# A change to a kernel

A Trainium2 kernel in raw Bass. Each change is traced through the code before it is run; then its result is given, and at the end why.

## The inputs

From the reference program:

~~~python
D_MODEL = 1024
BATCH = 1
SEQ = 256
DEPTH = 2
CTX_LEN = 256
GRID_W = 64
HEAD_DIM = 64
ROPE_THETA = 10000.0
EPS = 1e-6
NEG_INF = -1e30
D_FF = 2816
N_BRANCH = 4
BRANCH_W = 256
WA_Q_HEADS = 4
WA_KV_HEADS = 2
WA_WINDOW = 128
WA_BLOCK = 128
NA_HEADS = 4
NA_ROWS = 8
NA_COLS = 16
NA_QCOLS = 16
NA_KCOLS = 32
GA_Q_HEADS = 4
GA_KV_HEADS = 2
GA_BLOCK = 128
SSM_HEADS = 4
SSM_HEAD_DIM = 64
SSM_GROUPS = 2
SSM_STATE = 128
SSM_CONV = 5
SSM_CHUNK = 128
SSM_INNER = SSM_HEADS * SSM_HEAD_DIM
SSM_CONV_CH = SSM_INNER + 2 * SSM_GROUPS * SSM_STATE
IN_SIZES = (WA_Q_HEADS * HEAD_DIM, WA_KV_HEADS * HEAD_DIM, WA_KV_HEADS * HEAD_DIM,
            NA_HEADS * HEAD_DIM, NA_HEADS * HEAD_DIM, NA_HEADS * HEAD_DIM,
            GA_Q_HEADS * HEAD_DIM, GA_KV_HEADS * HEAD_DIM, GA_KV_HEADS * HEAD_DIM,
            SSM_INNER, SSM_CONV_CH, 2 * SSM_HEADS,
            N_BRANCH * D_MODEL)
kernel_name = 'hybrid_flow_backbone'
~~~

The reference program's inputs, by name, type and shape:

~~~text
x: float32 [1, 256, 1024]
c: float32 [1, 1024]
ctx: float32 [1, 256, 1024]
c_ctx: float32 [1024]
w_mod: float32 [2, 1024, 9216]
b_mod: float32 [2, 9216]
norm_ffn1: float32 [2, 1024]
ffn1_w_gate: float32 [2, 1024, 2816]
ffn1_w_up: float32 [2, 1024, 2816]
ffn1_w_down: float32 [2, 2816, 1024]
norm_mix: float32 [2, 1024]
w_in: float32 [2, 1024, 6920]
b_gate: float32 [2, 4096]
attn_sink: float32 [2, 4]
na_rpb: float32 [2, 4, 15, 31]
qk_norm_q: float32 [2, 64]
qk_norm_k: float32 [2, 64]
ssm_conv_w: float32 [2, 5, 768]
ssm_conv_b: float32 [2, 768]
ssm_dt_bias: float32 [2, 2, 4]
ssm_a_log: float32 [2, 2, 4]
ssm_d: float32 [2, 4]
ssm_norm: float32 [2, 256]
w_branch: float32 [2, 4, 256, 1024]
w_out: float32 [2, 1024, 1024]
norm_ffn2: float32 [2, 1024]
ffn2_w_gate: float32 [2, 1024, 2816]
ffn2_w_up: float32 [2, 1024, 2816]
ffn2_w_down: float32 [2, 2816, 1024]
final_norm: float32 [1024]
~~~

## The kernel

This version passes the check below. Parts that the changes do not touch are left out, as marked.

~~~python
from contextlib import ExitStack
import numpy as np
import concourse.bass as bass
from concourse import mybir
F32 = mybir.dt.float32
F32R = mybir.dt.float32r
ALU = mybir.AluOpType
ACT = mybir.ActivationFunctionType
AX_X = mybir.AxisListType.X
P = 128
LAYERS = 2
D = 1024
DC = D // P
LAT, CTX = 256, 256
TOK = LAT + CTX
FF = 2816
HD = 64
EPS = 1e-6
NEG = -1e30
BIG = 8.0
SCALE = HD ** -0.5
GRID_W, NA_ROWS, NA_COLS = 64, 8, 16
ROWS = LAT // GRID_W
CONV = 5
DT_COL = 2816
GATE_COL = DT_COL + 8
MOD_CHUNKS = 9 * DC
AQ, AK, AV, BQ, BK, BV, CQ, CK, CV, Z, XS, SB_, SC_ = 0, 2, 3, 4, 6, 8, 10, 12, 13, 14, 16, 18, 20
IN_CHUNKS = 22
QCHUNKS = [AQ, AQ + 1, BQ, BQ + 1, CQ, CQ + 1, Z, Z + 1]
KCHUNKS = [c for c in range(IN_CHUNKS) if c not in QCHUNKS]
VCHUNKS = [AV, BV, BV + 1, CV]
NORMED = [CQ, CQ + 1, CK]
ROTATED = [CQ, CQ + 1, CK, AQ, AQ + 1, AK]
SWAPPED = [AK, CK]
IN_ORDER = [XS, XS + 1, SB_, SB_ + 1, SC_, SC_ + 1, CQ, CQ + 1, CK, AQ, AQ + 1, AK, AV, BV, BV + 1, CV,
            Z, Z + 1, BQ, BQ + 1, BK, BK + 1]
PREP = {0: [("conv", 0)], 1: [("conv", 1)], 2: [("conv", 2)], 3: [("conv", 3)], 4: [("conv", 4)], 5: [("conv", 5)],
# ... lines 39 to 42 left out
V_BMOD, V_NORM, V_BGATE = 0, 72, 96
V_CONVW, V_CONVB, V_SNORM, V_QG, V_KG, V_FIN = 0, 30, 36, 38, 39, 40
PACK2 = 48
CONST_COLS = {}
# ... lines 47 to 52 left out
CONSTS = _at
FIRST_CONSTS = CONST_COLS["ones"][1]
def constants():
    c = np.zeros((P, CONSTS), np.float32)
    def put(name, a):
        lo, hi = CONST_COLS[name]
        c[:a.shape[0], lo:hi] = a
# ... lines 60 to 78 left out
    put("wmask", np.concatenate([np.where(np.abs(t * P + p - k) <= 128, 0.0, NEG) for t in range(2)], 1).astype(np.float32))
    qc, kc = p % GRID_W, k % GRID_W
    start = np.clip(qc - NA_COLS // 2, 0, GRID_W - NA_COLS)
    ok = (kc >= start) & (kc < start + NA_COLS)
    put("nvalid", np.where(ok, BIG, 0.0).astype(np.float32))
    put("nneg", np.where(ok, 0.0, NEG).astype(np.float32))
    pos = np.arange(LAT)
    axes = np.stack([pos // GRID_W, pos % GRID_W], 0).astype(np.float32)
    inv = (np.float32(1.0) / (np.float32(10000.0) ** (np.arange(HD // 4, dtype=np.float32) * np.float32(4.0) / np.float32(HD)))).astype(np.float32)
    ang = np.zeros((P, LAT), np.float32)
# ... lines 89 to 97 left out
class Signal:
    def __init__(self, nc, ctx, name, values, by=1):
        self.sem = ctx.enter_context(nc.semaphore(name))
        self.name, self.values, self.by, self.count = name, values, by, 0
    def done(self, ins, step=None):
        ins.then_inc(self.sem, self.by)
        self.count += self.by
        self.values[self.name, step] = self.count
    def mark(self, step):
        self.values[self.name, step] = self.count
    def wait(self, eng, step):
        eng.wait_ge(self.sem, self.values.get((self.name, step), self.by))
class Unit:
    def __init__(self, kind, rows, dmas):
        self.kind, self.rows, self.dmas = kind, rows, dmas
SLOTS = 4
SLOT_ROWS = 10
PARTS = [(0, 8), (8, 8), (16, 6)]
MOD_FIRST = 16
MOD_AT = {(0, 1, 0): (0, 16, 1), (0, 1, 1): (0, 32, 1), (0, 1, 2): (0, 48, 2),
          (0, 2, 0): (1, 0, 1), (0, 2, 1): (1, 16, 1), (0, 2, 2): (1, 32, 1),
          (1, 1, 0): (1, 44, 1), (1, 1, 2): (1, 60, 1)}
PORTIONS = {(0, "in"): (0, 2 * DC, (0,), ()), (0, "gate"): (2 * DC, 3 * DC, (), (0,)), (0, "rest"): (3 * DC, 9 * DC, (1, 2), (1, 2)),
# ... lines 121 to 123 left out
    def stage(name, n, kind, rows, dmas=1):
        first[name] = len(units)
        units.extend(Unit(kind, rows, dmas) for _ in range(n))
# ... lines 127 to 149 left out
def build(nc, values, x, c, ctx_tokens, c_ctx, w_mod, b_mod, norm_ffn1, ffn1_w_gate, ffn1_w_up, ffn1_w_down,
          norm_mix, w_in, b_gate, attn_sink, na_rpb, qk_norm_q, qk_norm_k, ssm_conv_w, ssm_conv_b, ssm_dt_bias,
          ssm_a_log, ssm_d, ssm_norm, w_branch, w_out, norm_ffn2, ffn2_w_gate, ffn2_w_up, ffn2_w_down, final_norm,
          consts, out):
# ... lines 154 to 156 left out
    with ExitStack() as ctx:
        def sb(name, shape, dt=F32, where=ctx):
            return where.enter_context(nc.sbuf_tensor(name, shape, dt))
        def signal(name, by=1):
            return Signal(nc, ctx, name, values, by)
        X = sb("X", [P, DC, TOK])
# ... lines 163 to 203 left out
        with ExitStack() as region:
            Q = sb("Q", [P, 8, TOK], F32, region)
            with ExitStack() as mixer:
                K = sb("K", [P, 14, TOK], F32, mixer)
# ... lines 208 to 219 left out
        bias_rows = nc.dram_tensor("bias_rows", (LAYERS, 4, 2 * ROWS - 1, GRID_W, P), F32, kind="Internal").ap()
        mod_rows = nc.dram_tensor("mod_rows", (LAYERS, 2, 4, MOD_CHUNKS * P), F32, kind="Internal").ap()
        bank = [ctx.enter_context(nc.psum_tensor(f"bank{b}", [P, TOK], F32)) for b in range(8)]
        def const(name):
            lo, hi = CONST_COLS[name]
            return cst[:, lo:hi]
        def chunk(c):
            return Q[:, QCHUNKS.index(c)] if c in QCHUNKS else K[:, KCHUNKS.index(c)]
        loaded = [ctx.enter_context(nc.semaphore(f"loaded{s}")) for s in range(SLOTS)]
        unit_done = ctx.enter_context(nc.semaphore("unit_done"))
        hi_made = ctx.enter_context(nc.semaphore("hi_made"))
        lo_made = ctx.enter_context(nc.semaphore("lo_made"))
        silu_done = ctx.enter_context(nc.semaphore("silu_done"))
        inner_made = ctx.enter_context(nc.semaphore("inner_made"))
        inner_hi_made = ctx.enter_context(nc.semaphore("inner_hi_made"))
        inner_lo_made = ctx.enter_context(nc.semaphore("inner_lo_made"))
        added = ctx.enter_context(nc.semaphore("added"))
        gate_done = ctx.enter_context(nc.semaphore("gate_done"))
        gated = ctx.enter_context(nc.semaphore("gated"))
        branch_added = ctx.enter_context(nc.semaphore("branch_added"))
        mod_copied = ctx.enter_context(nc.semaphore("mod_copied"))
        mod_stored = ctx.enter_context(nc.semaphore("mod_stored"))
        mod_loads = signal("mod_loads", 16)
        mod_turned = signal("mod_turned")
        start_loads = signal("start_loads", 16)
        const_loads = signal("const_loads", 16)
        cond_loads = signal("cond_loads", 16)
        pack_loads = signal("pack_loads", 16)
        layer_loads = signal("layer_loads", 16)
        bias_loads = signal("bias_loads", 16)
        rows_written = signal("rows_written", 16)
        out_stored = signal("out_stored", 16)
        pe_start = signal("pe_start")
# ... lines 253 to 304 left out
        def attention_tasks(last_layer):
            return [(br, h, st, qt) for br in range(3) for h in range(4) for st in range(1 if last_layer else 2) for qt in range(2)]
        SOURCES = (2, 3, 0, 1)
        def first_part(last_layer, t):
            per = 1 if last_layer else 2
            return t // per if t % per == 0 else None
        def second_part(last_layer, t):
            per = 1 if last_layer else 2
            return t // per if t % per == per - 1 else None
        def spread_head(slot):
            return slot // 5 if slot is not None and slot % 5 == 0 and slot < 20 else None
        def source_step(slot):
            if slot is None or slot < 0 or slot >= 20 or slot % 5 == 0:
                return None
            h, i = slot // 5, slot % 5 - 1
            return 4 * h + i, h, SOURCES[i]
        def behind(slot, lag):
            return None if slot is None else slot - lag
        def value_column(br, h):
            return (h // 2 * HD, P + h * HD, 3 * P + h // 2 * HD)[br]
        def dve_link(dve, ins):
            dve_chain.done(ins, dve_chain.count)
            dve.wait_ge(dve_chain.sem, dve_chain.count)
        def act_link(act, ins):
            act_chain.done(ins, act_chain.count)
            act.wait_ge(act_chain.sem, act_chain.count)
        block = ctx.enter_context(nc.Block())
        def tokens(l, name):
            return LAT if l == LAYERS - 1 and name in ("q", "merge", "ffn2") else TOK
        def in_tokens(l, c):
            return tokens(l, "q") if c in QCHUNKS or c >= SC_ else TOK
        def streams(n):
            return range(n // LAT)
# ... lines 338 to 350 left out
        COND_AT = 256 + 2 * PACK2
        def start_chunks(i):
            return range(2 * i, 2 * i + 2)
        TURN_AT = 5
        def next_norm(l, name):
            if name == (1, 2):
                return (l, "mix"), TOK
            if name == "out":
                return (l, 2), tokens(l, "ffn2")
            if name == (2, 2):
                return ((l + 1, 1), TOK) if l + 1 < LAYERS else (("final", 0), LAT)
            return None, 0
        n_roots = {next_norm(l, name)[0]: 3 * l + i for l in range(LAYERS) for i, name in enumerate([(1, 2), "out", (2, 2)])}
        def next_modulation(l, name, d):
            if (l, name, d) == (0, (1, 0), 0):
                return [(0, "gate")]
            if name == (1, 2) and d == TURN_AT:
                return [(l, "rest")]
            return [(l + 1, "in")] if name == (2, 2) and d == TURN_AT and l + 1 < LAYERS else []
        @block.sync
        def _(sp):
            def columns(w, l, col, rows=None, row0=0):
                v = w[l].rearrange("(c p) n -> p c n", p=P)
                if rows is not None:
                    v = v[:, row0:row0 + rows, :]
                return v[:, :, bass.ds(col, P)]
            def load(u, i, per, *sources):
                unit = units[u]
                if u >= SLOTS or not isinstance(i, int):
                    old = units[u - SLOTS + per[0]]
                    if old.kind == "mod":
                        sp.wait_ge(unit_done, u - SLOTS + 1 + i * per[0])
                    else:
                        sp.wait_ge(lo_made, old.product - per[1] + 1 + i * per[1])
                for rows, src in sources:
                    sp.dma_start(raw[unit.slot][:, rows[0]:rows[1], :], src).then_inc(loaded[unit.slot], 16)
            def stage(u0, n, source):
                for j in range(SLOTS):
                    load(u0 + j, 0, (0, 0), *source(j))
                turns = (n - SLOTS) // SLOTS
                if turns > 0:
                    with sp.Fori(1, turns + 1) as i:
                        for j in range(SLOTS):
                            load(u0 + j, i, (SLOTS, SLOTS), *source(i * SLOTS + j))
                for j in range(SLOTS * (turns + 1), n):
                    load(u0 + j, 0, (0, 0), *source(j))
            cond_loads.done(sp.dma_start(cond_in[0:DC, :], c.rearrange("a (r c) -> (a r) c", c=P)))
            cond_loads.done(sp.dma_start(cond_in[DC:2 * DC, :], c_ctx.rearrange("(r c) -> r c", c=P)), "all")
            for l in range(LAYERS):
                if l == 0:
                    stage(first["mod"], MOD_FIRST, lambda j: [((0, DC), columns(w_mod, 0, j * P))])
                for ffn in (1, 2):
                    wg, wu, wd = ffn_weights[ffn]
                    if ffn == 2:
# ... lines 405 to 407 left out
                        def merge_unit(k, d, i):
                            load(u0 + k, i, (SLOTS, SLOTS) if not isinstance(i, int) else (0, 0),
                                 ((0, DC), columns(w_in, l, GATE_COL + k * D + d * P)),
                                 ((DC, DC + 2), w_branch[l, k].rearrange("(c p) n -> p c n", p=P)[:, :, bass.ds(d * P, P)]))
                        for k in range(4):
                            merge_unit(k, 0, 0)
# ... lines 414 to 422 left out
                        def turn_loads(i, per):
                            for j in range(4):
                                for q in range(ahead):
                                    load(u0 + step * j + q, i, per, ((0, DC), columns(
                                        w_mod, extra[0], i * (4 * ahead * P) + (extra[1] + ahead * j + q) * P)))
                                load(u0 + step * j + step - 1, i, per,
                                     ((0, DC), columns((wg, wu)[j % 2], l, i * (2 * P) + (c0 + j // 2) * P)))
# ... lines 430 to 437 left out
        def split_hi(act, n, i=0, per=(0, 0)):
            if n >= len(product_units):
                return
            unit = units[product_units[n]]
            act.wait_ge(loaded[unit.slot], unit.loaded + i * (16 * unit.dmas * per[0] // SLOTS))
            if n >= 2:
                act.wait_ge(unit_done, product_units[n - 2] + 1 + i * per[0])
            act.activation(w_hi[n % 2][:, 0:unit.rows, :], raw[unit.slot][:, 0:unit.rows, :], ACT.Copy).then_inc(hi_made, 1)
        def split_lo(dve, n, i=0, per=(0, 0)):
            if n >= len(product_units):
                return
            unit = units[product_units[n]]
            dve.wait_ge(hi_made, n + 1 + i * per[1])
            dve.tensor_tensor(w_lo[n % 2][:, 0:unit.rows, :], raw[unit.slot][:, 0:unit.rows, :],
                              w_hi[n % 2][:, 0:unit.rows, :].bitcast(F32), ALU.subtract).then_inc(lo_made, 1)
        def turns(eng, n_turns, body):
            body(0)
            if n_turns > 2:
                with eng.Fori(1, n_turns - 1) as i:
                    body(i)
            if n_turns > 1:
                body(n_turns - 1)
        def at(u0, j, i, step=1):
            j = step * j + step - 1
            return (u0 + 4 * step * i + j, 0, (0, 0)) if isinstance(i, int) else (u0 + j, i, (4 * step, 4))
        def step_of(l, ffn, part):
            return 1 + MOD_AT[l, ffn, part][2] if (l, ffn, part) in MOD_AT else 1
# ... lines 465 to 470 left out
        portion_fours = {(0, "in"): MOD_FIRST // 4, (0, "gate"): mod_first[0, 1, 1], (0, "rest"): mod_first[0, 2, 0],
                         (1, "in"): mod_first[1, 1, 0], (1, "rest"): mod_first["end"]}
        @block.tensor
        def _(pe):
            def product(u, i, per, psum, rows, rhs, before=None, row0=0, signal_it=True):
# ... lines 476 to 487 left out
            def first_pair(a, b, n, key, between=None):
                for u, i, per in (a, b):
                    pe.wait_ge(lo_made, units[u].product + 1 + i * per[1])
                for step in range(DC + 2):
                    for which, ((u, _, _), k) in enumerate(((a, step), (b, step - 2))):
                        if not 0 <= k < DC:
                            continue
                        if which == 0:
                            h_made.wait(pe, (*key, k))
                        s = units[u].product % 2
                        psum, hi, lo = bank[which][:, 0:n], h_hi[:, k, 0:n], h_lo[:, k, 0:n]
                        pe.matmul(psum, w_hi[s][:, k, :], hi, start=(k == 0), stop=False)
                        pe.matmul(psum, w_hi[s][:, k, :], lo, start=False, stop=False)
                        mm = pe.matmul(psum, w_lo[s][:, k, :], hi, start=False, stop=(k == DC - 1))
                        if k == DC - 1:
                            mm.then_inc(unit_done, 1)
                            if which == 0 and between:
                                between()
            def h_rhs(n):
                return lambda k: (h_hi[:, k, 0:n], h_lo[:, k, 0:n])
            def sum_square(key, n, k):
                squares.wait(pe, (key, k))
                mm = pe.matmul(bank[6][:, 0:n], const("ones"), wa[:, k % 2, 0:n], start=(k == 0), stop=(k == DC - 1))
                sums.done(mm, (key, k))
            def modulation(u, i, per, j, m):
                unit = units[u]
                pe.wait_ge(loaded[unit.slot], unit.loaded + i * (16 * per[0] // SLOTS))
                if j == 0 and m is not None:
                    pe.wait_ge(mod_copied, m)
                for k in range(DC):
                    rows = slice(32 * (k % 4), 32 * (k % 4) + 32)
                    mm = pe.matmul(bank[7][rows, j * P:(j + 1) * P], cact[:, k, :], raw[unit.slot][:, k, :],
                                   start=(k < 4), stop=(k >= 4))
                mm.then_inc(unit_done, 1)
            def turn_modulation(l, portion):
                mod_loads.wait(pe, (l, portion))
                r0, r1, _, _ = PORTIONS[l, portion]
                n = r1 - r0
                pe.wait_ge(mod_copied, portion_fours[l, portion])
                for s in range(2):
                    for j in range(4):
                        mm = pe.matmul(bank[7][:, s * MOD_CHUNKS + r0:s * MOD_CHUNKS + r1], scores_flat[0:n, (4 * s + j) * P:(4 * s + j + 1) * P],
                                       const("ident")[0:n, 0:n], start=(j == 0), stop=(j == 3))
                mod_turned.done(mm, (l, portion))
# ... lines 532 to 559 left out
            def between(l, name, d):
                key, n = next_norm(l, name)
                if key and d > 0:
                    sum_square(key, n, d - 1)
                for args in next_modulation(l, name, d):
                    turn_modulation(*args)
                if key and d == DC - 1:
                    sum_square(key, n, d)
            def down(l, ffn, part, n):
                u0, a0 = first["down", l, ffn, part], add_first[l, (ffn, part)]
                rows = PARTS[part][1]
                last = inner_first[l, ffn, part] + rows
                for d in range(DC):
                    if a0 + d >= 2:
                        pe.wait_ge(added, a0 + d - 1)
                    product(u0 + d, 0, (0, 0), bank[4 + d % 2][:, 0:n], rows, lambda k: (inner_hi[:, k, 0:n], inner_lo[:, k, 0:n]),
                            (lambda k: pe.wait_ge(inner_lo_made, last - rows + k + 1)) if d == 0 else None)
                    between(l, (ffn, part), d)
            def prepare(l, step, i):
# ... lines 579 to 625 left out
                elif step == "cum":
                    prepared.wait(pe, (l, "tok", 0))
                    act_prepared.wait(pe, (l, "swap", 0))
                    for st in range(2):
                        n_mm = 0
                        for j in range(2):
                            for src, tri in ((tokf, "trif"), (tokb, "trib")):
                                strip = const(tri)[:, P - j * P:P - j * P + LAT]
                                mm = pe.matmul(bank[5][0:8, st * LAT:(st + 1) * LAT], src[:, 2 * st + j, :], strip,
                                               start=(n_mm == 0), stop=(n_mm == 3))
                                n_mm += 1
                elif step == "tot":
                    prepared.wait(pe, (l, "x", 0))
                    for j in range(2):
                        mm = pe.matmul(bank[6][:, 0:8], const("ones"), tok[:, 2 + j, 8:16], start=(j == 0), stop=(j == 1))
                elif step == "cumtok":
                    prepared.wait(pe, (l, "cum", 0))
                    for t in range(4):
                        mm = pe.transpose(bank[4][:, t * 8:t * 8 + 8], dt_t[:, t * P:(t + 1) * P], const("ident")[0:8, 0:8])
                else:
                    return
                prep_done.done(mm, (l, step, i))
            cond_loads.wait(pe, "all")
            const_loads.wait(pe, "first")
            pe_start.done(pe.transpose(bank[0][:, COND_AT:COND_AT + 2 * DC], cond_in[:, :], const("ident")[0:2 * DC, 0:2 * DC]), "cond")
            def turn_packs():
                start_loads.wait(pe, "all")
                for l in range(LAYERS):
                    pe.transpose(bank[0][:, l * P:(l + 1) * P], pack1[:, l, :], const("ident"))
                for l in range(LAYERS):
                    mm = pe.transpose(bank[0][:, 256 + l * PACK2:256 + (l + 1) * PACK2], pack2[:, l, :], const("ident")[0:PACK2, 0:PACK2])
                pe_start.done(mm, "packs")
            for l in range(LAYERS):
                last_layer = l == LAYERS - 1
                if l == 0:
                    cond_ready.wait(pe, "c")
                    cleared.wait(pe, "all")
                    for i in range(MOD_FIRST // 4):
                        for j in range(4):
                            modulation(*at(first["mod"], j, i), j, i or None)
                        if i == 1:
                            turn_packs()
                        for k in start_chunks(i):
                            if k == 0:
                                pack_loads.wait(pe, "all")
                            if k >= 3:
                                start_copied.wait(pe, ("x", k - 3))
                            for t in range(4):
                                mm = pe.transpose(bank[1 + k % 3][:, t * P:(t + 1) * P], x_in[:, t, k * P:(k + 1) * P], const("ident"))
                            pe_start.done(mm, ("x", k))
                            if k > 0:
                                sum_square((0, 1), TOK, k - 1)
                    sum_square((0, 1), TOK, DC - 1)
                    turn_modulation(0, "in")
                for part in range(len(PARTS)):
                    up(l, 1, part, TOK)
                    down(l, 1, part, TOK)
                u0 = first["in", l]
                for pos, c in enumerate(IN_ORDER):
                    if pos >= 4:
                        projected.wait(pe, (l, IN_ORDER[pos - 4]))
                    if pos == 0:
                        pe.wait_ge(inner_made, inner_first[l, 1, 2] + PARTS[2][1])
                        first_pair((u0, 0, (0, 0)), (u0 + 1, 0, (0, 0)), TOK, (l, "mix"))
                    if pos >= 2:
                        product(u0 + pos, 0, (0, 0), bank[pos % 4][:, 0:in_tokens(l, c)], DC, h_rhs(in_tokens(l, c)))
                    for step, i in PREP.get(pos, ()):
                        prepare(l, step, i)
                tasks = attention_tasks(last_layer)
                n_tasks = len(tasks)
                n = tokens(l, "q")
                def mix(job):
                    br, h, st, _ = tasks[2 * job]
                    if job >= 1:
                        y_stored.wait(pe, (l, job - 1))
                    turned_copied.wait(pe, (l, 2 * job + 1))
                    row = HD * (h % 2)
                    v0 = value_column(br, h)
                    tiles = range(4) if st == 0 else range(2, 4)
                    for t in tiles:
                        mm = pe.matmul(bank[4][row:row + HD, 0:LAT], v_tok[:, t, v0:v0 + HD], turned_probs[job % 2][:, t, :],
                                       start=(t == tiles[0]), stop=(t == tiles[-1]))
                    mixed.done(mm, (l, job))
                def spread_sums(h, r):
                    if h > 0 or r > 0:
                        spread.wait(pe, (l, h - 1 + r, 1 - r))
                    mm = pe.matmul(bank[6][:, :], const("sel")[0:8, (4 * r + h) * P:(4 * r + h + 1) * P], dt_t[:, :],
                                   start=True, stop=True)
                    cum_spread.done(mm, (l, h, r))
                for t in range(n_tasks + 5):
                    head = spread_head(first_part(last_layer, t))
                    if t == 0:
                        projected.wait(pe, (l, IN_ORDER[-1]))
                        act_prepared.wait(pe, (l, "swap", 0))
                        prepared.wait(pe, (l, "cumtok", 0))
                    if head is not None:
                        spread_sums(head, 0)
                    if t < n_tasks:
                        br, h, st, qt = tasks[t]
                        if t >= 2:
                            exped.wait(pe, (l, t - 2))
                        row = HD * (h % 2)
                        q = chunk((AQ, BQ, CQ)[br] + h // 2)[row:row + HD, st * LAT + qt * P:st * LAT + (qt + 1) * P]
                        if br == 1:
                            k = chunk(BK + h // 2)
                        elif h // 2 == h % 2:
                            k = chunk((AK, None, CK)[br])
                        else:
                            k = k_swap[:, br // 2]
                        keys = slice(0, TOK) if st == 0 else slice(LAT, TOK)
                        mm = pe.matmul(bank[t % 2][:, 0:TOK - keys.start], q, k[row:row + HD, keys], start=True, stop=True)
                        scored.done(mm, (l, t))
                    if 2 <= t < n_tasks + 2:
                        s = t - 2
                        if s >= 2:
                            turned_copied.wait(pe, (l, s - 2))
                        normalised.wait(pe, (l, s))
                        for kt in range(4 if tasks[s][2] == 0 else 2):
                            mm = pe.transpose(bank[2 + s % 2][:, kt * P:(kt + 1) * P], probs[:, s % 2, kt * P:(kt + 1) * P], const("ident"))
                        turned.done(mm, (l, s))
                    if t % 2 == 0 and 0 <= (t - 4) // 2 < n_tasks // 2:
                        mix((t - 4) // 2)
                    slot = second_part(last_layer, t)
                    head = spread_head(slot)
                    if head is not None:
# ... lines 751 to 761 left out
                    if found:
# ... lines 763 to 766 left out
                        weighed.wait(pe, (l, step))
                        row = HD * (h % 2)
                        mm = pe.matmul(bank[7][row:row + HD, 0:nn], x_tok[:, s, h * HD:(h + 1) * HD], weighed_by[step % 2][:, 0:nn],
                                       start=(step % 4 == 0), stop=(step % 4 == 3))
                        ssm_done.done(mm, (l, step))
# ... lines 772 to 814 left out
        def _(act):
            def square(key, n, k):
                if k >= 2:
                    sums.wait(act, (key, k - 2))
                squares.done(act.activation(wa[:, k % 2, 0:n], X[:, k, 0:n], ACT.Square), (key, k))
            def root(key, psum_signal, step, psum, dst, scale):
                psum_signal.wait(act, step)
                roots.done(act.activation(dst, psum, ACT.Sqrt, bias=eps_col[0:psum.shape[0], 0:1], scale=scale), key)
            def norm_block(l, which, n, mod_i):
                root((l, which), sums, ((l, which), DC - 1), bank[6][:, 0:n], rstd[:, 0:n], 1.0 / D)
                vectors.wait(act, (l, "in" if mod_i == 0 else "rest"))
                for k in range(DC):
                    normed.wait(act, (l, which, k))
                    for st in streams(n):
                        cols = slice(st * LAT, (st + 1) * LAT)
                        ins = act.activation(h_hi[:, k, cols], wa[:, k % 2, cols], ACT.Identity,
                                             bias=mod[:, 3 * mod_i * DC + k, st:st + 1])
                    h_hi_made.done(ins, (l, which, k))
            def up(l, ffn, part, n):
# ... lines 834 to 836 left out
                def body(i):
                    straight = isinstance(i, int)
                    for j in range(4):
# ... lines 840 to 850 left out
                        if j % 2 == 1:
                            act.wait_ge(inner_made, i * 2 + (c + 1))
                            act.activation(inner_hi[:, bass.ds(i * 2 + j // 2, 1), 0:n], wb[:, (j // 2) % 2:(j // 2) % 2 + 1, 0:n],
                                           ACT.Copy).then_inc(inner_hi_made, 1)
                turns(act, PARTS[part][1] // 2, body)
            def copy_modulation(done, m):
                act.wait_ge(unit_done, done)
                if not (isinstance(m, int) and m == 0):
                    act.wait_ge(mod_stored, m * 32)
                act.activation(mod_row[:, :], bank[7][:, :], ACT.Copy).then_inc(mod_copied, 1)
            def block_splits(l, name, u0):
                key, n = next_norm(l, name)
                for d in range(DC):
                    if key and d == 0:
                        act.activation(early_root[:, n_roots[key]:n_roots[key] + 1], eps_col[:, 0:1], ACT.Sqrt)
                    split_hi(act, units[u0].product + d + 2)
                    if key:
                        act.wait_ge(added, add_first[l, name] + d + 1)
                        square(key, n, d)
            def prepare(l, step, i):
# ... lines 871 to 892 left out
                elif step == "dt":
# ... lines 894 to 899 left out
                    soft.done(act.activation(da_t[:, :], dt_t[:, :], ACT.Ln, bias=const("ones")[0:8, 0:1]), (l, "dt"))
            const_loads.done(act.dma_start(cst[:, 0:FIRST_CONSTS], consts[:, 0:FIRST_CONSTS]), "first")
            pack_loads.done(act.dma_start(x_in[:, 0:2, :], x[0].rearrange("(t p) d -> p t d", p=P)))
            pack_loads.done(act.dma_start(x_in[:, 2:4, :], ctx_tokens[0].rearrange("(t p) d -> p t d", p=P)), "all")
            start_loads.done(act.dma_start(pack1[0:MOD_CHUNKS, :, :], b_mod.rearrange("l (r c) -> r l c", c=P)))
            for n, w in enumerate((norm_ffn1, norm_mix, norm_ffn2)):
# ... lines 906 to 917 left out
            for l in range(LAYERS):
                start_loads.done(act.dma_start(pack2[V_FIN:V_FIN + DC, l, :], final_norm.rearrange("(r c) -> r c", c=P)))
            start_loads.mark("all")
            cleared.wait(act, "all")
            pe_start.wait(act, "cond")
            for st in range(2):
                cond_ready.done(act.activation(cact[:, :, st], bank[0][:, COND_AT + st * DC:COND_AT + (st + 1) * DC], ACT.Silu), "c")
            for l in range(LAYERS):
                last_layer = l == LAYERS - 1
                if l == 0:
                    for i in range(MOD_FIRST // 4):
# ... lines 929 to 934 left out
                        for k in start_chunks(i):
# ... lines 936 to 938 left out
                            square((0, 1), TOK, k)
                    const_loads.done(act.dma_start(cst[:, FIRST_CONSTS:CONSTS], consts[:, FIRST_CONSTS:CONSTS]), "all")
                    for s in range(2):
                        split_hi(act, s)
# ... lines 943 to 950 left out
                for pos, c in enumerate(IN_ORDER):
                    n = in_tokens(l, c)
                    split_hi(act, units[u0 + pos].product + 2)
                    act.wait_ge(unit_done, u0 + pos + 1)
                    src = bank[pos % 4][:, 0:n]
                    if XS <= c < XS + 6:
                        i = c - XS
                        if i >= 2:
                            convolved.wait(act, (l, i - 2))
                        else:
                            pads_cleared.wait(act, l)
                        ins = act.activation(padded[i % 2][:, 0:n // LAT, 2:2 + LAT], src.rearrange("p (s t) -> p s t", t=LAT), ACT.Copy)
                    else:
                        ins = act.activation(chunk(c)[:, 0:n], src, ACT.Silu if c in (Z, Z + 1) else ACT.Copy)
                    projected.done(ins, (l, c))
                    for step, i in PREP.get(pos, ()):
# ... lines 967 to 970 left out
                def store_y(job):
                    br, h, st, _ = tasks[2 * job]
                    row = HD * (h % 2)
                    mixed.wait(act, (l, job))
                    y_stored.done(act.activation(chunk((AQ, BQ, CQ)[br] + h // 2)[row:row + HD, st * LAT:(st + 1) * LAT],
                                                 bank[4][row:row + HD, 0:LAT], ACT.Copy), (l, job))
                def copy_spread(h, r):
                    cum_spread.wait(act, (l, h, r))
                    if h > 0:
                        decay_arg.wait(act, (l, 4 * h - 1, r))
                    spread.done(act.activation(wa[:, r, :], bank[6][:, :], ACT.Copy), (l, h, r))
# ... lines 982 to 1045 left out
                def merge_turn(d):
                    straight = isinstance(d, int)
                    for k in range(4):
                        _, ii, per = at(u0, k, d)
                        split_hi(act, n0 + k + 2 + (4 * d if straight else 0), ii, per)
                        act.wait_ge(unit_done, u0 + k + 1 + d * 4)
                        if not (straight and d == 0 and k < 2):
                            act.wait_ge(gated, d * 4 + (g0 + k - 1))
                        act.activation(wa[:, k % 2, 0:n], bank[k][:, 0:n], ACT.Sigmoid,
                                       bias=vec1[:, l, bass.ds(d + (V_BGATE + k * DC), 1)]).then_inc(gate_done, 1)
                turns(act, DC, merge_turn)
                for k in range(DC):
# ... lines 1058 to 1074 left out
        def _(dve):
            def link(ins):
                dve_link(dve, ins)
            def split_h(key, n, source, k):
                h_hi_made.wait(dve, (*key, k))
                h_made.done(dve.tensor_tensor(h_lo[:, k, 0:n], source, h_hi[:, k, 0:n].bitcast(F32), ALU.subtract), (*key, k))
# ... lines 1081 to 1104 left out
            def up(l, ffn, part, n):
# ... lines 1106 to 1108 left out
                def body(i):
                    straight = isinstance(i, int)
                    for j in range(4):
# ... lines 1112 to 1121 left out
                        if j % 2 == 1:
                            dve.wait_ge(inner_hi_made, i * 2 + (c + 1))
                            at_chunk = bass.ds(i * 2 + j // 2, 1)
                            dve.tensor_tensor(inner_lo[:, at_chunk, 0:n], wb[:, b:b + 1, 0:n],
                                              inner_hi[:, at_chunk, 0:n].bitcast(F32), ALU.subtract).then_inc(inner_lo_made, 1)
                turns(dve, PARTS[part][1] // 2, body)
            def add_block(l, name, u0, n, gate_i):
                for d in range(DC):
                    split_lo(dve, units[u0 + d].product + 2)
                    for args in next_modulation(l, name, d):
                        modulation_vectors(*args)
                    dve.wait_ge(unit_done, u0 + d + 1)
                    for st in streams(n):
                        cols = slice(st * LAT, (st + 1) * LAT)
                        ins = dve.scalar_tensor_tensor(out=X[:, d, cols], in0=bank[4 + d % 2][:, cols], scalar=gatev[:, gate_i, d, st:st + 1],
                                                       in1=X[:, d, cols], op0=ALU.mult, op1=ALU.add)
                    ins.then_inc(added, 1)
# ... lines 1139 to 1155 left out
            def prepare(l, step, i):
                if step in ("v", "rope", "x", "tok", "cum", "tot", "cumtok"):
                    prep_done.wait(dve, (l, step, i))
                if step == "conv":
# ... lines 1160 to 1164 left out
                    for j in range(CONV):
                        src = padded[i % 2][:, 0:nn // LAT, j:j + LAT]
                        w = vec2[:, l, V_CONVW + 6 * j + i:V_CONVW + 6 * j + i + 1]
                        if j == 0:
                            ins = dve.tensor_scalar(acc, src, w, None, ALU.mult)
                        else:
                            ins = dve.scalar_tensor_tensor(out=acc, in0=src, scalar=w, in1=acc, op0=ALU.mult, op1=ALU.add)
                        if j < CONV - 1:
                            link(ins)
# ... lines 1174 to 1209 left out
                elif step == "cumtok":
# ... lines 1211 to 1213 left out
                    prepared.done(ins, (l, "cumtok", 0))
            start_loads.wait(dve, "all")
            for l in range(LAYERS):
                for g in range(2):
# ... lines 1218 to 1222 left out
            for l in range(LAYERS):
# ... lines 1224 to 1320 left out
                y_made.wait(dve, (l, 7))
                u0 = first["merge", l]
                n0, g0 = units[u0].product, l * 4 * DC
                def merge_turn(d):
                    straight = isinstance(d, int)
                    for k in range(4):
                        _, ii, per = at(u0, k, d)
                        split_lo(dve, n0 + k + 2 + (4 * d if straight else 0), ii, per)
                        dve.wait_ge(unit_done, u0 + k + 1 + d * 4)
                        dve.wait_ge(gate_done, d * 4 + (g0 + k + 1))
                        merged = Q[:, bass.ds(d, 1), 0:nq]
                        work = wb[:, k % 2:k % 2 + 1, 0:nq]
                        branch = bank[4 + k][:, 0:nq].unsqueeze(1)
                        gate = wa[:, k % 2:k % 2 + 1, 0:nq]
                        if k == 1 and not (straight and d == 0):
                            dve.wait_ge(branch_added, d * 3 + 3 * l * DC)
                        dve.tensor_tensor(merged if k == 0 else work, gate, branch, ALU.mult).then_inc(gated, 1)
                        if k > 0:
                            dve.wait_ge(gated, d * 4 + (g0 + k + 1))
                            if k > 1:
                                dve.wait_ge(branch_added, d * 3 + (3 * l * DC + k - 1))
                            dve.tensor_tensor(merged, merged, work, ALU.add).then_inc(branch_added, 1)
                turns(dve, DC, merge_turn)
                for k in range(DC):
                    split_h((l, "merged"), nq, Q[:, k, 0:nq], k)
                add_block(l, "out", first["out", l], nq, 1)
                n = tokens(l, "ffn2")
                norm_block(l, 2, n, 2)
                for part in range(len(PARTS)):
                    up(l, 2, part, n)
                    add_block(l, (2, part), first["down", l, 2, part], n, 2)
            roots.wait(dve, "final")
            link(dve.reciprocal(rstd[:, 0:LAT], rstd[:, 0:LAT]))
            for k in range(DC):
                normed.done(dve.scalar_tensor_tensor(out=X[:, k, 0:LAT], in0=X[:, k, 0:LAT], scalar=vec2[:, 0, V_FIN + k:V_FIN + k + 1],
                                                     in1=rstd[:, 0:LAT], op0=ALU.mult, op1=ALU.mult), ("final", k))
        @block.gpsimd
        def _(pool):
            pool.memset(eps_col[:, :], EPS)
            pool.memset(tokf[:, :, :], 0.0)
            pool.memset(tokb[:, :, :], 0.0)
            cleared.done(pool.memset(cact[:, :, :], 0.0), "all")
            def store_modulation(l, chunk0, m):
                pool.wait_ge(mod_copied, m + 1)
                for s in range(2):
                    pool.dma_start(mod_rows[l, s, :, bass.ds(chunk0 * P, 4 * P)], mod_row[s::32, :]).then_inc(mod_stored, 16)
            def load_modulation(l, portion):
                pool.wait_ge(mod_stored, 32 * portion_fours[l, portion])
                r0, r1, _, _ = PORTIONS[l, portion]
                if portion != "in":
                    mod_turned.wait(pool, (l, "gate" if (l, portion) == (0, "rest") else "in"))
                elif l > 0:
                    y_made.wait(pool, (l - 1, 7))
                mod_loads.done(pool.dma_start(scores_flat[0:r1 - r0, :].rearrange("r (q c) -> r q c", c=P),
                                              mod_rows[l].rearrange("s j (r c) -> r (s j) c", c=P)[r0:r1]), (l, portion))
            def small_loads(l):
                if l > 0:
                    y_made.wait(pool, (l - 1, 7))
                layer_loads.done(pool.dma_start(sink8[:, :], attn_sink[l:l + 1, :].to_broadcast([P, 4])))
                layer_loads.done(pool.dma_start(dtv[:, 0:1], ssm_dt_bias[l].rearrange("a (b o) -> (a b) o", o=1)))
                layer_loads.done(pool.dma_start(dtv[:, 1:2], ssm_a_log[l].rearrange("a (b o) -> (a b) o", o=1)))
                layer_loads.done(pool.dma_start(wdt_raw[:, :, :], w_in[l].rearrange("(c p) n -> p c n", p=P)[:, :, DT_COL:GATE_COL]), l)
                if l == 0:
                    rows_written.wait(pool, "all")
                for h in range(4):
                    for qr in range(ROWS):
                        t, a = qr // 2, qr % 2
                        src = bass.AP(bias_rows.tensor, bias_rows[l, h, ROWS - 1 - qr, 0, NA_COLS - 1:NA_COLS].offset,
                                      [[P - 1, GRID_W], [GRID_W * P, ROWS], [1, GRID_W]])
                        bias_loads.done(pool.dma_start(
                            nbias[a * GRID_W:(a + 1) * GRID_W, h, t, :].rearrange("p (r c) -> p r c", r=ROWS), src), l)
            for l in range(LAYERS):
                for h in range(4):
                    row = na_rpb[l, h, NA_ROWS - ROWS, 0:1]
                    src = bass.AP(row.tensor, row.offset, [[2 * NA_COLS - 1, 2 * ROWS - 1], [0, GRID_W], [1, P]])
                    rows_written.done(pool.dma_start(bias_rows[l, h], src), "all")
            def neighbourhood_bias(l):
                const_loads.wait(pool, "all")
                bias_loads.wait(pool, l)
                tiles = [(h, t) for h in range(4) for t in range(2)]
                for h, t in tiles:
                    pool_chain.done(pool.tensor_tensor(nbias[:, h, t, :], nbias[:, h, t, :], const("nvalid"), ALU.mult), (l, h, t))
                for h, t in tiles:
                    pool_chain.wait(pool, (l, h, t))
                    bias_ready.done(pool.tensor_tensor(nbias[:, h, t, :], nbias[:, h, t, :], const("nneg"), ALU.add), l)
            small_loads(0)
            with pool.Fori(0, MOD_FIRST // 4) as i:
                store_modulation(0, i * 4, i)
            load_modulation(0, "in")
            for key in sorted(MOD_AT):
                l, chunk0, ahead = MOD_AT[key]
                if key == (0, 1, 1):
                    load_modulation(0, "gate")
                    neighbourhood_bias(0)
                if key == (0, 2, 0):
                    load_modulation(0, "rest")
                if key == (1, 1, 0):
                    load_modulation(1, "in")
                    small_loads(1)
                    neighbourhood_bias(1)
                m0 = mod_first[key]
                with pool.Fori(0, PARTS[key[2]][1] // 2 * ahead) as i:
                    store_modulation(l, i * 4 + chunk0, i + m0)
            load_modulation(1, "rest")
_INS = ['x', 'c', 'ctx', 'c_ctx', 'w_mod', 'b_mod', 'norm_ffn1', 'ffn1_w_gate', 'ffn1_w_up', 'ffn1_w_down',
        'norm_mix', 'w_in', 'b_gate', 'attn_sink', 'na_rpb', 'qk_norm_q', 'qk_norm_k', 'ssm_conv_w', 'ssm_conv_b',
        'ssm_dt_bias', 'ssm_a_log', 'ssm_d', 'ssm_norm', 'w_branch', 'w_out', 'norm_ffn2', 'ffn2_w_gate',
        'ffn2_w_up', 'ffn2_w_down', 'final_norm']
_OUTS = [((1, LAT, D), 'float32')]
def kernel(**inputs):
    import numpy as _np
    import concourse.bacc as _bacc
    from concourse import mybir as _mybir
    from concourse.bass_utils import run_bass_kernel_spmd as _run
    arrays = {f"in_{name}_dram": _np.ascontiguousarray(inputs[name]) for name in _INS}
    arrays["in_consts_dram"] = constants()
    values = {}
    for _ in range(2):
        nc = _bacc.Bacc("TRN2", target_bir_lowering=False, num_devices=1)
        args = [nc.dram_tensor(n, a.shape, _mybir.dt.from_np(a.dtype), kind="ExternalInput").ap() for n, a in arrays.items()]
        for i, (shape, dtype) in enumerate(_OUTS):
            args.append(nc.dram_tensor(f"out_{i}_dram", shape, _mybir.dt.from_np(_np.dtype(dtype)), kind="ExternalOutput").ap())
        build(nc, values, *args)
    r = _run(nc, [arrays], core_ids=[0])
    return r.results[0]["out_0_dram"]
~~~

## The check

Each version is built for the chip and then run in the instruction-level simulator with its race detector on. The run must end, and the outputs must be finite and agree with the reference within bounds. A version can fail by a data race, a semaphore race, a deadlock, NaN or inf, wrong values, a read of memory that it has not written, or a refusal by the build. The simulator fills memory that was never written with NaN and refuses most reads of bytes that still belong to an earlier tile.

## Change 1, to the kernel above

~~~diff
--- before.py
+++ after.py
@@ -1389,11 +1389,6 @@
                                       [[P - 1, GRID_W], [GRID_W * P, ROWS], [1, GRID_W]])
                         bias_loads.done(pool.dma_start(
                             nbias[a * GRID_W:(a + 1) * GRID_W, h, t, :].rearrange("p (r c) -> p r c", r=ROWS), src), l)
-            for l in range(LAYERS):
-                for h in range(4):
-                    row = na_rpb[l, h, NA_ROWS - ROWS, 0:1]
-                    src = bass.AP(row.tensor, row.offset, [[2 * NA_COLS - 1, 2 * ROWS - 1], [0, GRID_W], [1, P]])
-                    rows_written.done(pool.dma_start(bias_rows[l, h], src), "all")
             def neighbourhood_bias(l):
                 const_loads.wait(pool, "all")
                 bias_loads.wait(pool, l)
@@ -1403,7 +1398,6 @@
                 for h, t in tiles:
                     pool_chain.wait(pool, (l, h, t))
                     bias_ready.done(pool.tensor_tensor(nbias[:, h, t, :], nbias[:, h, t, :], const("nneg"), ALU.add), l)
-            small_loads(0)
             with pool.Fori(0, MOD_FIRST // 4) as i:
                 store_modulation(0, i * 4, i)
             load_modulation(0, "in")
@@ -1411,6 +1405,12 @@
                 l, chunk0, ahead = MOD_AT[key]
                 if key == (0, 1, 1):
                     load_modulation(0, "gate")
+                    for l in range(LAYERS):
+                        for h in range(4):
+                            row = na_rpb[l, h, NA_ROWS - ROWS, 0:1]
+                            src = bass.AP(row.tensor, row.offset, [[2 * NA_COLS - 1, 2 * ROWS - 1], [0, GRID_W], [1, P]])
+                            rows_written.done(pool.dma_start(bias_rows[l, h], src), "all")
+                    small_loads(0)
                     neighbourhood_bias(0)
                 if key == (0, 2, 0):
                     load_modulation(0, "rest")
~~~

### Trace

1. The diff by hunk.
   - Hunk 1 removes the eight `bias_rows[l, h]` DMAs (`rows_written`) that stood before `neighbourhood_bias`.
   - Hunk 2 removes `small_loads(0)` before the first store loop. It touches `sink8`, `dtv`, `wdt_raw`, `nbias`, `layer_loads` and `bias_loads`.
   - Hunk 3 inserts both inside `if key == (0, 1, 1):`, after `load_modulation(0, "gate")` and before `neighbourhood_bias(0)`. The inserted block contains `for l in range(LAYERS):`.

2. Do the moved row writes still precede their readers? `small_loads(0)` runs `rows_written.wait(pool, "all")` before the loads that read `bias_rows`. The count is 8 DMAs x 16 = 128, and the wait asks for all 128. The Trainium skill's DMA page says that only the full increment means that the data has landed. Many DMAs share this semaphore, but the wait takes the grand total, so no partial fill can meet it. Layer 1 rows are written in the same loop, long before `small_loads(1)`. This closes.

3. Do counts change? `layer_loads` for layer 0 is still 4 x 16 = 64. `bias_loads` for layer 0 is 4 heads x 4 rows x 16 = 256. `neighbourhood_bias(0)` waits for `bias_loads` with key 0, now straight after the DMAs are issued. The first loads after the `rows_written` wait are ordered with the Pool arithmetic by that wait. Closed.

4. Can the delay make a cycle? Pool reaches key (0,1,1) after 4 startup stores, the load of "in", key (0,1,0) with 8//2*1 = 4 stores, and the "gate" load. The "gate" load waits for `mod_turned` "in", issued by PE before FFN1. The inserted DMAs wait on nothing except `rows_written`. While they are issued, ACT's next modulation copy may wait on `mod_stored`, but Pool proceeds without needing that copy. The consumers of `layer_loads` and `bias_ready` are in left-out lines, so an early wait on `layer_loads` cannot be excluded. The name `wdt_raw` and the "dt" step place its use in the in-projection, but the lines are not visible.

5. What does the inserted loop do to names? The enclosing code is `l, chunk0, ahead = MOD_AT[key]`, in the same Python function `_(pool)`. At key (0,1,1) this gives l=0, chunk0=32, ahead=1. The inserted `for l in range(LAYERS):` assigns the same local and leaves l=1. `small_loads(0)` and `neighbourhood_bias(0)` have their own parameter and do not restore it. Does anything later in that iteration use `l`? Yes: `store_modulation(l, i * 4 + chunk0, i + m0)`. `m0 = mod_first[key]` and `chunk0` are unaffected.

6. The loop for that key has `PARTS[1][1] // 2 * ahead` = 8//2*1 = 4 trips:
   - i=0 stores chunks 32 to 35.
   - i=1 stores 36 to 39.
   - i=3 stores 44 to 47.

   All go to `mod_rows[1, s]` instead of `mod_rows[0, s]`, for both s. The data is layer 0's modulation.

7. Does another store fill layer 0 chunks 32 to 47? Startup writes 0 to 15 and (0,1,0) writes 16 to 31. Key (0,1,2) reassigns l=0 and makes 6//2*2 = 6 trips from 48, which writes 48 to 71. The remaining keys have l=1. So `mod_rows[0, :, :, 32*128:48*128]` is never written.

8. Who reads it? At key (0,2,0), `load_modulation(0, "rest")` takes `PORTIONS[0, "rest"]` = (24, 72) and loads rows 24 to 71 into `scores_flat[0:48]`. Its wait `mod_stored >= 32 * portion_fours` is met, since every store still increments. Rows 8 to 23 of that tile come from unwritten DRAM, which the simulator fills with NaN.

9. What follows? `turn_modulation(0, "rest")` multiplies `scores_flat[0:48, ...]` by `const("ident")[0:48, 0:48]` on PE. NaN times zero is NaN, so the sum over 48 partitions spoils every output column of the portion, not only those 16. `bank[7]` then feeds the modulation vectors of mixer and FFN2 (body left out), and X after that.

10. Is the wrong layer-1 data also a race? Chunks 32 to 43 are rewritten at (0,2,2), with 3 trips, and 44 to 59 at (1,1,0). ACT's `act.wait_ge(mod_stored, m * 32)` before each copy, followed by Pool's `mod_copied` wait before the store, orders each store after all earlier ones. Layer 1 is repaired in order, with no race. Semaphore counts are unchanged, so no hang arises from this slip.

11. Weighing. The move of the loads is ordered by `rows_written`, with an unseen consumer of `layer_loads` as a residual doubt. The rebinding of `l` is certain on every schedule: 16 chunks of layer 0 go to layer 1's rows, and the "rest" load picks up never-written DRAM. The failure should appear as NaN coming through the transposing matmul into the modulation. It could also be labelled an unwritten read, but the NaN fill makes a NaN report likelier.

Verdict before the run: it produces NaN or inf (chance of passing: 3 in 100).

### Result

The version produced NaN or inf.

~~~text
NonfiniteError: mod_rows has 16384 nan elements, 33.33333333333333%
~~~

## Trying a fix

Steps 5 to 8 found it. The message's 16384 of `mod_rows` are chunks 32 to 47: 16 rows x 8 x 128, one third of the 48 x 1024 elements that `load_modulation(0, "rest")` reads. The inserted loop needs its own variable, so that `store_modulation` keeps l=0.

~~~diff
--- before.py
+++ after.py
@@ -1406,9 +1406,9 @@
                 if key == (0, 1, 1):
                     load_modulation(0, "gate")
-                    for l in range(LAYERS):
+                    for layer in range(LAYERS):
                         for h in range(4):
-                            row = na_rpb[l, h, NA_ROWS - ROWS, 0:1]
+                            row = na_rpb[layer, h, NA_ROWS - ROWS, 0:1]
                             src = bass.AP(row.tensor, row.offset, [[2 * NA_COLS - 1, 2 * ROWS - 1], [0, GRID_W], [1, P]])
-                            rows_written.done(pool.dma_start(bias_rows[l, h], src), "all")
+                            rows_written.done(pool.dma_start(bias_rows[layer, h], src), "all")
                     small_loads(0)
                     neighbourhood_bias(0)
~~~

With `layer` as the loop's name, `l` stays 0 at key (0, 1, 1) and chunks 32 to 47 reach layer 0's rows. Nothing later in that iteration reads `h`, `row` or `src`, and all counts stay. The failing run already reached the "rest" load, past the copies of FFN1, so an early deadlock on `layer_loads` is unlikely. What remains is a left-out consumer in the mixer that relies on the earlier loads without its own wait. Chance of passing: 93 in 100.

The patched version passed the check.

The pass confirms the cause: with `layer` as the loop's name the check finds no NaN, and the row writes and `small_loads(0)` stay where the change put them. The patch cures the fault, adds no order and gives up nothing. The forecast's doubt about left-out consumers raised no report in this run. No hunk of the change was tested alone, and the patched version was not run on a chip.

## Why change 1 failed

The deciding rule is Python scoping in the code: a `for` loop has no scope of its own, so its variable keeps its last value in `_(pool)`. Before the change the row loop stood ahead of `for key in sorted(MOD_AT):`, whose unpacking set `l` again. A chip would be harmed too: chunks 32 to 47 of layer 0's modulation are stored under layer 1, and the load takes whatever DRAM held in their place.

The trace in hindsight. The forecast was right. Step 5 decided it, and steps 6 to 8 carried it to the unwritten rows. Step 3 says of the bias loads that they "are ordered with the Pool arithmetic by that wait", which as written is the wait on `rows_written`; the one that orders them is `bias_loads.wait(pool, l)`, since the wait on `rows_written` comes before those loads. Step 11 forecasts "NaN coming through the transposing matmul", but the message names `mod_rows`, the source of the load before it. Step 9's spread through `bank[7]` was not shown by the run. Step 4 left the consumers of `layer_loads` open because their lines are left out; the patched version keeps `small_loads(0)` late and passed, so the delay caused no deadlock and no reported race in that run.

To carry over. When a loop is moved within a Python function, check whether its variable rebinds a name that a later statement reads before it is set again, then list which address ranges are still written. A semaphore that counts stores does not show where they went.
